# Peeling the last item out of the expert loop on the scalar, vector and tensor engines, with its gate transposes moved to another bank

A Trainium2 kernel in raw Bass, reviewed for correctness before it was run.

## The reference

~~~python
import math
import jax, jax.numpy as jnp
from jax import lax
import numpy as np
D_MODEL = 1024
BATCH = 1
SEQ = 256
DEPTH = 1
N_MEM = 256
N_HEADS_A = 8
HEAD_DIM_A = 64
WIDTH_A = N_HEADS_A * HEAD_DIM_A
DILATED_PATTERNS = ((128, 1), (512, 4), (2048, 16))
N_HEADS_B = 8
QK_NOPE_DIM = 64
QK_ROPE_DIM = 32
V_DIM_B = 64
WIDTH_B = N_HEADS_B * V_DIM_B
Q_LORA_RANK = 256
KV_LORA_RANK = 128
ROPE_THETA = 10000.0
MIX_WIDTH = WIDTH_A + WIDTH_B
IN_PROJ_WIDTH = 3 * WIDTH_A + Q_LORA_RANK + KV_LORA_RANK + QK_ROPE_DIM
NUM_BUCKETS = 32
MAX_DISTANCE = 1024
N_HEADS_MEM = 4
HEAD_DIM_MEM = D_MODEL // N_HEADS_MEM
N_EXPERTS = 32
TOP_K = 4
D_EXPERT = D_MODEL
SWIGLU_LIMIT = 7.0
SWIGLU_ALPHA = 1.702
EXPERT_BLOCK = 256
Q_BLOCK = 128
EPS = 1e-6
NEG_INF = -1e30
kernel_name = "hybrid_dilated_mla_moe_encoder"
def rmsnorm(x, g):
    xf = x.astype(jnp.float32)
    y = xf * lax.rsqrt(jnp.mean(xf * xf, axis=-1, keepdims=True) + EPS)
    return (y * g.astype(jnp.float32)).astype(x.dtype)
def rope_cos_sin(positions):
    inv_freq = ROPE_THETA ** (-jnp.arange(0, QK_ROPE_DIM, 2, dtype=jnp.float32) / QK_ROPE_DIM)
    ang = positions.astype(jnp.float32)[..., None] * inv_freq
    return jnp.cos(ang), jnp.sin(ang)
def apply_rope(x, cos, sin):
    x1, x2 = jnp.split(x.astype(jnp.float32), 2, axis=-1)
    return jnp.concatenate([x1 * cos - x2 * sin, x1 * sin + x2 * cos], axis=-1).astype(x.dtype)
def rel_bucket(rel):
    nb = NUM_BUCKETS // 2
    max_exact = nb // 2
    ret = (rel > 0).astype(jnp.int32) * nb
    n = jnp.abs(rel)
    nf = jnp.maximum(n, max_exact).astype(jnp.float32)
    large = max_exact + (jnp.log(nf / max_exact) / math.log(MAX_DISTANCE / max_exact)
                         * (nb - max_exact)).astype(jnp.int32)
    large = jnp.minimum(large, nb - 1)
    return ret + jnp.where(n < max_exact, n, large)
def dilated_attention(q, k, v, positions, rel_bias):
    b, s = q.shape[:2]
    n_blocks = s // Q_BLOCK
    scale = HEAD_DIM_A ** -0.5
    def block(i):
        q0 = i * Q_BLOCK
        qb = lax.dynamic_slice_in_dim(q, q0, Q_BLOCK, axis=1)
        qpos = lax.dynamic_slice_in_dim(positions, q0, Q_BLOCK, axis=1)
        qidx = q0 + jnp.arange(Q_BLOCK)
        outs, lses = [], []
        for window, dil in DILATED_PATTERNS:
            half = window // (2 * dil)
            offs = jnp.arange(-half, half + 1) * dil
            kidx = qidx[:, None] + offs[None, :]
            valid = (kidx >= 0) & (kidx < s)
            kidx = jnp.clip(kidx, 0, s - 1)
            kg = k[:, kidx]
            vg = v[:, kidx]
            rel = positions[:, kidx] - qpos[:, :, None]
            bias = rel_bias[rel_bucket(rel)]
            sc = (jnp.einsum('bqhd,bqkhd->bqkh', qb, kg).astype(jnp.float32) * scale
                  + bias.astype(jnp.float32))
            sc = jnp.where(valid[None, :, :, None], sc, NEG_INF)
            lse = jax.nn.logsumexp(sc, axis=2)
            p = jnp.exp(sc - lse[:, :, None, :])
            outs.append(jnp.einsum('bqkh,bqkhd->bqhd', p, vg.astype(jnp.float32)))
            lses.append(lse)
        wts = jax.nn.softmax(jnp.stack(lses, axis=0), axis=0)
        o = jnp.sum(wts[..., None] * jnp.stack(outs, axis=0), axis=0)
        return o.astype(q.dtype)
    o = lax.map(block, jnp.arange(n_blocks))
    return o.transpose(1, 0, 2, 3, 4).reshape(b, s, WIDTH_A)
def mla_attention(q_nope, q_pe, k_nope, k_pe, v):
    b, s = q_nope.shape[:2]
    nb = s // Q_BLOCK
    scale = (QK_NOPE_DIM + QK_ROPE_DIM) ** -0.5
    def to_blocks(t):
        return t.reshape(b, nb, Q_BLOCK, *t.shape[2:]).swapaxes(0, 1)
    def block(args):
        qn, qp = args
        sc = (jnp.einsum('bqhd,bkhd->bhqk', qn, k_nope)
              + jnp.einsum('bqhr,bkr->bhqk', qp, k_pe)).astype(jnp.float32) * scale
        p = jax.nn.softmax(sc, axis=-1)
        return jnp.einsum('bhqk,bkhd->bqhd', p.astype(v.dtype), v)
    o = lax.map(block, (to_blocks(q_nope), to_blocks(q_pe)))
    return o.swapaxes(0, 1).reshape(b, s, WIDTH_B)
def hybrid_mixer(xn, positions, cos, sin, w_in, g_q_a, w_q_b, g_kv_a, w_kv_b,
                 rel_bias, g_out_a, g_out_b, w_o):
    b, s, _ = xn.shape
    z = xn @ w_in
    cuts = [WIDTH_A, 2 * WIDTH_A, 3 * WIDTH_A, 3 * WIDTH_A + Q_LORA_RANK,
            3 * WIDTH_A + Q_LORA_RANK + KV_LORA_RANK]
    qa, ka, va, zq, zkv, zkpe = jnp.split(z, cuts, axis=-1)
    shp_a = (b, s, N_HEADS_A, HEAD_DIM_A)
    o_a = dilated_attention(qa.reshape(shp_a), ka.reshape(shp_a), va.reshape(shp_a),
                            positions, rel_bias)
    q = (rmsnorm(zq, g_q_a) @ w_q_b).reshape(b, s, N_HEADS_B, QK_NOPE_DIM + QK_ROPE_DIM)
    q_nope, q_pe = jnp.split(q, [QK_NOPE_DIM], axis=-1)
    q_pe = apply_rope(q_pe, cos[:, :, None, :], sin[:, :, None, :])
    kv = (rmsnorm(zkv, g_kv_a) @ w_kv_b).reshape(b, s, N_HEADS_B, QK_NOPE_DIM + V_DIM_B)
    k_nope, v_b = jnp.split(kv, [QK_NOPE_DIM], axis=-1)
    k_pe = apply_rope(zkpe, cos, sin)
    o_b = mla_attention(q_nope, q_pe, k_nope, k_pe, v_b)
    o = jnp.concatenate([rmsnorm(o_a, g_out_a), rmsnorm(o_b, g_out_b)], axis=-1)
    return o @ w_o
def memory_cross_attention(hn, mem, g_mem, w_mq, w_mkv, w_mo):
    b, s, _ = hn.shape
    m = mem.shape[1]
    q = (hn @ w_mq).reshape(b, s, N_HEADS_MEM, HEAD_DIM_MEM)
    kv = (rmsnorm(mem, g_mem) @ w_mkv).reshape(b, m, 2, N_HEADS_MEM, HEAD_DIM_MEM)
    k, v = kv[:, :, 0], kv[:, :, 1]
    sc = jnp.einsum('bqhd,bmhd->bhqm', q, k).astype(jnp.float32) * HEAD_DIM_MEM ** -0.5
    p = jax.nn.softmax(sc, axis=-1)
    o = jnp.einsum('bhqm,bmhd->bqhd', p.astype(v.dtype), v).reshape(b, s, D_MODEL)
    return o @ w_mo
def moe_ffn(hn, w_router, b_router, w_gate_up, b_gate_up, w_down, b_down):
    b, s, d = hn.shape
    t = b * s
    xt = hn.reshape(t, d)
    logits = (xt @ w_router + b_router).astype(jnp.float32)
    top_val, top_idx = lax.top_k(logits, TOP_K)
    gates = jax.nn.softmax(top_val, axis=-1)
    n_assign = t * TOP_K
    flat_e = top_idx.reshape(-1)
    order = jnp.argsort(flat_e)
    sorted_e = flat_e[order]
    sorted_tok = (order // TOP_K).astype(jnp.int32)
    counts = jnp.bincount(flat_e, length=N_EXPERTS)
    padded = ((counts + EXPERT_BLOCK - 1) // EXPERT_BLOCK) * EXPERT_BLOCK
    ends = jnp.cumsum(padded)
    pad_start = ends - padded
    start = jnp.cumsum(counts) - counts
    dest = pad_start[sorted_e] + (jnp.arange(n_assign) - start[sorted_e])
    n_blk = -(-n_assign // EXPERT_BLOCK) + N_EXPERTS
    m_pad = n_blk * EXPERT_BLOCK
    tok_buf = jnp.zeros((m_pad,), jnp.int32).at[dest].set(sorted_tok)
    gate_buf = jnp.zeros((m_pad,), xt.dtype).at[dest].set(
        gates.reshape(-1)[order].astype(xt.dtype))
    block_expert = jnp.clip(
        jnp.searchsorted(ends, jnp.arange(n_blk) * EXPERT_BLOCK, side='right'),
        0, N_EXPERTS - 1)
    def expert_block(args):
        e, tok = args
        xb = xt[tok]
        gu = xb @ w_gate_up[e] + b_gate_up[e]
        gate, up = jnp.split(gu, 2, axis=-1)
        gate = jnp.minimum(gate, SWIGLU_LIMIT)
        up = jnp.clip(up, -SWIGLU_LIMIT, SWIGLU_LIMIT)
        hmid = (up + 1.0) * (gate * jax.nn.sigmoid(SWIGLU_ALPHA * gate))
        return hmid @ w_down[e] + b_down[e]
    out = lax.map(expert_block, (block_expert, tok_buf.reshape(n_blk, EXPERT_BLOCK)))
    out = out.reshape(m_pad, d) * gate_buf[:, None]
    y = jnp.zeros((t, d), xt.dtype).at[tok_buf].add(out)
    return y.reshape(b, s, d)
def setup_inputs(seed: int = 0) -> dict:
    key = jax.random.key(seed)
    ks = jax.random.split(key, 32)
    f32 = jnp.float32
    L = DEPTH
    def nrm(k, shape, scale):
        return jax.random.normal(k, shape, f32) * scale
    def gain(k, shape):
        return 1.0 + 0.05 * jax.random.normal(k, shape, f32)
    x = nrm(ks[0], (BATCH, SEQ, D_MODEL), 1.0)
    mem = nrm(ks[1], (BATCH, N_MEM, D_MODEL), 1.0)
    positions = (jnp.arange(SEQ, dtype=jnp.int32)[None, :]
                 + jax.random.randint(ks[2], (BATCH, 1), 0, 1024, dtype=jnp.int32))
    return {
        "x": x,
        "mem": mem,
        "positions": positions,
        "g_mix": gain(ks[3], (L, D_MODEL)),
        "w_in": nrm(ks[4], (L, D_MODEL, IN_PROJ_WIDTH), D_MODEL ** -0.5),
        "g_q_a": gain(ks[5], (L, Q_LORA_RANK)),
        "w_q_b": nrm(ks[6], (L, Q_LORA_RANK, N_HEADS_B * (QK_NOPE_DIM + QK_ROPE_DIM)), Q_LORA_RANK ** -0.5),
        "g_kv_a": gain(ks[7], (L, KV_LORA_RANK)),
        "w_kv_b": nrm(ks[8], (L, KV_LORA_RANK, N_HEADS_B * (QK_NOPE_DIM + V_DIM_B)), KV_LORA_RANK ** -0.5),
        "rel_bias": nrm(ks[9], (NUM_BUCKETS, N_HEADS_A), 0.5),
        "g_out_a": gain(ks[10], (L, WIDTH_A)),
        "g_out_b": gain(ks[11], (L, WIDTH_B)),
        "w_o": nrm(ks[12], (L, MIX_WIDTH, D_MODEL), MIX_WIDTH ** -0.5),
        "g_xattn": gain(ks[13], (L, D_MODEL)),
        "g_mem": gain(ks[14], (L, D_MODEL)),
        "w_mq": nrm(ks[15], (L, D_MODEL, D_MODEL), D_MODEL ** -0.5),
        "w_mkv": nrm(ks[16], (L, D_MODEL, 2 * D_MODEL), D_MODEL ** -0.5),
        "w_mo": nrm(ks[17], (L, D_MODEL, D_MODEL), D_MODEL ** -0.5),
        "g_moe": gain(ks[18], (L, D_MODEL)),
        "w_router": nrm(ks[19], (L, D_MODEL, N_EXPERTS), D_MODEL ** -0.5),
        "b_router": nrm(ks[20], (L, N_EXPERTS), 0.01),
        "w_gate_up": nrm(ks[21], (L, N_EXPERTS, D_MODEL, 2 * D_EXPERT), D_MODEL ** -0.5),
        "b_gate_up": nrm(ks[22], (L, N_EXPERTS, 2 * D_EXPERT), 0.02),
        "w_down": nrm(ks[23], (L, N_EXPERTS, D_EXPERT, D_MODEL), D_EXPERT ** -0.5),
        "b_down": nrm(ks[24], (L, N_EXPERTS, D_MODEL), 0.02),
        "g_final": gain(ks[25], (D_MODEL,)),
    }
def reference(x, mem, positions, g_mix, w_in, g_q_a, w_q_b, g_kv_a, w_kv_b, rel_bias,
              g_out_a, g_out_b, w_o, g_xattn, g_mem, w_mq, w_mkv, w_mo, g_moe,
              w_router, b_router, w_gate_up, b_gate_up, w_down, b_down, g_final):
    cos, sin = rope_cos_sin(positions)
    h = x
    for l in range(DEPTH):
        h = h + hybrid_mixer(rmsnorm(h, g_mix[l]), positions, cos, sin, w_in[l], g_q_a[l],
                             w_q_b[l], g_kv_a[l], w_kv_b[l], rel_bias, g_out_a[l],
                             g_out_b[l], w_o[l])
        h = h + memory_cross_attention(rmsnorm(h, g_xattn[l]), mem, g_mem[l], w_mq[l],
                                       w_mkv[l], w_mo[l])
        h = h + moe_ffn(rmsnorm(h, g_moe[l]), w_router[l], b_router[l], w_gate_up[l],
                        b_gate_up[l], w_down[l], b_down[l])
    return rmsnorm(h, g_final)
_drawn_inputs = setup_inputs
def setup_inputs(seed=0):
    import zlib
    import numpy as np
    out = dict(_drawn_inputs(seed))
    spreads = {}
    factors = {'g_xattn': 3.959, 'g_mem': 2.746, 'b_gate_up': 6.829, 'b_down': 7.861, 'b_router': 3.597}
    for name, (base, spread) in spreads.items():
        noise = np.random.default_rng([zlib.crc32(name.encode()), seed]).standard_normal(out[name].shape)
        drawn = base * np.exp(spread * noise) if base else spread * noise
        out[name] = __import__('jax').numpy.asarray(drawn.astype(out[name].dtype))
    for name, factor in factors.items():
        out[name] = (out[name] * factor).astype(out[name].dtype)
    return out
~~~

## The kernel before

This version passed the check below.

Parts that the change does not touch are left out, as marked.

~~~python
import concourse.bass as bass
from concourse import mybir
from contextlib import ExitStack
import numpy as np
P = 128
D = 1024
SEQ = 256
TT = SEQ // P
KC = D // P
HEADS, DH = 8, 64
WA = HEADS * DH
QL, KVL = 256, 128
ROPE, NOPE = 32, 64
DQB = NOPE + ROPE
ZW = 3 * WA + QL + KVL + ROPE
ZN = ZW // 4
MH, MDH = 4, 256
NB = 32
NE, TOPK = 32, 4
BLK = 64
NOVF = SEQ * TOPK // BLK
NITEM = NE + NOVF
ROWS = 2
SLOT = ROWS * 2048
NGU, NDN = KC // ROWS, KC // (2 * ROWS)
NCH = NGU + NDN
NSLOT = 12
LEAD = 2
PAIRED = range(7, 27)
QUARTERED = range(NSLOT, NSLOT + NCH + 2)
LAST_UP, LAST_DOWN = (NE - 1) * NCH + NGU - 1, NE * NCH - 1
EPS = 1e-6
NORMS = ("x", "mem", "z", "o", "h", "h2", "f")
MEANS = {"x": 1, "mem": 2, "z": 3, "o": 4, "h": 5, "h2": 6, "f": 8}
SCALES = {"x": 1, "z": 2, "h": 3, "h2": 4, "f": 6}
BIG = 4096.0
LIMIT, ALPHA = 7.0, 1.702
PATTERNS = ((128, 1), (512, 4), (2048, 16))
LARGE = (8, 15, 27, 50, 91, 166, 305, 559)
FROM = list(range(8)) + list(LARGE)
ORDER = list(range(15, 0, -1)) + [0] + list(range(17, 32))
STEPS = [-1e9] + [1 - FROM[b + 1] for b in range(14, 0, -1)] + [0] + [FROM[b - 16] for b in range(17, 32)]
C_ID = 0
C_UP = C_ID + P
C_IOTA = C_UP + P
C_EXP = C_IOTA + SEQ
C_STEP = C_EXP + NE
C_FREQ = C_STEP + 1
C_MOD = C_FREQ + ROPE // 2
C_ITEM = C_MOD + NE
C_END = C_ITEM + NITEM
G_MIX, G_X, G_MEM, G_MOE, G_OUT, G_QA, G_KVA = 0, 8, 16, 24, 32, 40, 42
G_END = 43
FRONT = 64
EXTRA = 512
# ... lines 56 to 71 left out
def encoder_kernel(nc, x, xT, mem, pos, pos_col, posk, consts, log_counts, w_in, w_q_b, w_kv_b, rel_cur, rel_prev, w_o,
# ... lines 73 to 76 left out
    ALU = mybir.AluOpType
    ACT = mybir.ActivationFunctionType
    X = mybir.AxisListType.X
    ctx = ExitStack()
    with ctx:
        def sb(name, cols, dt=f32):
            return ctx.enter_context(nc.sbuf_tensor(name, [P, cols], dt))
# ... lines 84 to 175 left out
        NL = 4
        NPAIR, NSET = HEADS, 3
# ... lines 178 to 188 left out
        quad = ctx.enter_context(nc.psum_tensor("quad", [P, 2048], f32))
        bank = [quad[:, 512 * i:512 * (i + 1)] for i in range(4)]
        y_banks = ctx.enter_context(nc.psum_tensor("y_banks", [P, 2048], f32))
# ... lines 192 to 209 left out
        S = {n: ctx.enter_context(nc.semaphore(n)) for n in names}
        ld_eighth = [ctx.enter_context(nc.semaphore(f"ld_eighth{k}")) for k in range(KC)]
        ld_mkv = [ctx.enter_context(nc.semaphore(f"ld_mkv{k}")) for k in range(KC)]
        ld_tail = {LAST_UP: ld_eighth[0:4], LAST_DOWN: ld_eighth[4:8]}
        ld_slot = [ctx.enter_context(nc.semaphore(f"ld_slot{i}")) for i in range(NSLOT)]
# ... lines 215 to 239 left out
        NU = 2 * HEADS * TT
# ... lines 241 to 249 left out
        WO_BANKS = (0, 1, 2, 3, 6, 4, 5, 7)
# ... lines 251 to 254 left out
        def _(sp):
# ... lines 256 to 322 left out
            def refill_in_quarters(j, lasts):
                e, c = divmod(j - NSLOT, NCH)
                for q in range(4):
                    if q < 3:
                        sp.wait_ge(S["parts_used"], lasts[e] * 3 * NCH + (3 * c + q + 1))
                    else:
                        slot_free(j, lasts)
                    load_quarter(j, q, ld_slot[j % NSLOT])
            def slot_free(j, lasts):
                e, c = divmod(j - NSLOT, NCH)
                sp.wait_ge(S["chunks_used"], lasts[e] * NCH + (c + 1))
            sp.wait_ge(S["counts_ready"], 1)
            lasts = {0: sp.value_load(last0_i[0:1, :], min_val=0, max_val=NITEM - 1)}
            for e in range(LEAD, NE):
                if e == LEAD + 1:
                    sp.wait_ge(S["ends_ready"], 1)
                if e > LEAD:
                    lasts = {e - LEAD: last_of(e - LEAD)}
# ... lines 341 to 356 left out
            for i, (t, n) in enumerate(((1, 0), (0, 1), (1, 1), (0, 0))):
                if (t, n) == (0, 1):
                    sp.wait_ge(S["fin_pool"], 1)
                else:
                    sp.wait_ge(S["fin_ready"], (1, None, 2, 3)[i])
                sp.dma_start(out[t * P:(t + 1) * P, n * 512:(n + 1) * 512], h[:, t, n * 512:(n + 1) * 512]).then_inc(S["st_out"], 16)
            sp.wait_ge(S["st_out"], 16 * 4)
        @block.scalar
        def _(act):
# ... lines 366 to 391 left out
            for i in range(0, 8, 2):
                act.wait_ge(S["z_mm"], i + 1)
                act.activation(z[:, i // 4, (i % 4) * ZN:(i % 4 + 1) * ZN], bank[i][:, 0:ZN], ACT.Copy,
                               scale=stats_of["x"][3][:, i // 4:i // 4 + 1]).then_inc(S["z_act"], 1)
            act.wait_ge(S["z_act"], 4)
            act.wait_ge(S["z_vec"], 4)
# ... lines 398 to 403 left out
            def mem_keys(j, b):
                act.wait_ge(S["kT_mm"], j + 1)
                act.activation(kT_mem[:, 2 * j:2 * j + 2, :], spl(bank[b][:, :], 2), ACT.Copy).then_inc(S["kT_ready"], 1)
            def mem_values_out(j, b):
                act.wait_ge(S["v_mm"], j + 1)
                t, n = divmod(j, 2)
                act.activation(v_mem[:, t, n * 512:(n + 1) * 512], bank[b][:, :], ACT.Copy).then_inc(S["v_ready"], 1)
            mem_keys(0, 6)
            mem_keys(1, 7)
            act.wait_ge(S["rs_ready"], SCALES["z"])
            for j in range(4):
                act.wait_ge(S["qb_mm"], j + 1)
                t, n = divmod(j, 2)
                act.activation(qb[:, t, n * 384:(n + 1) * 384], bank[j][:, 0:384], ACT.Copy,
                               scale=stats_of["z"][3][:, t:t + 1]).then_inc(S["qb_ready"], 1)
            for j in range(2):
                act.wait_ge(S["aT_mm"], j + 1)
                act.activation(qT_a[:, 2 * j:2 * j + 2, :], spl(bank[j][:, :], 2), ACT.Copy,
                               scale=-DH ** -0.5).then_inc(S["qTa_ready"], 1)
            mem_keys(2, 4)
            mem_keys(3, 5)
            mem_values_out(0, 6)
            mem_values_out(1, 7)
            for j in range(4):
                act.wait_ge(S["q96_mm"], j + 1)
                act.activation(qT96[0:DQB, 2 * j:2 * j + 2, :], spl(bank[j][0:DQB, :], 2), ACT.Copy,
                               scale=DQB ** -0.5).then_inc(S["q96_ready"], 1)
            for j in range(4):
                act.wait_ge(S["k96_mm"], j + 1)
                act.activation(kT96[0:DQB, 2 * j:2 * j + 2, :], spl(bank[4 + j][0:DQB, :], 2), ACT.Copy).then_inc(S["k96_ready"], 1)
            def exponentials(c):
                act.wait_ge(S["s_read"], c + 1)
# ... lines 436 to 444 left out
            def transposed(c):
                act.wait_ge(S["pT_mm"], c + 1)
                if c >= 2:
                    act.wait_ge(S["pv_mm"], c - 1)
                act.activation(probT[:, c % 2, 0, :, :], spl(bank[4][:, :], 2), ACT.Copy).then_inc(S["pT_act"], 1)
            def pair_out(c):
                act.wait_ge(S["pv_mm"], c + 1)
                o = bank[6][:, 0:SEQ]
                act.activation(oT[:, c, :], o, ACT.Copy, scale=gain[:, G_OUT + c:G_OUT + c + 1]).then_inc(S["oT_ready"], 1)
                dst = square_s[:, c % 2, :] if c % 4 else square_sum[:, c // 4, :]
                if c >= 2 and (c - 2) % 4:
# ... lines 456 to 474 left out
            for j in range(4):
                act.wait_ge(S["qm_mm"], j + 1)
                act.activation(qT_m[:, 2 * j:2 * j + 2, :], spl(bank[4 + j][:, :], 2), ACT.Copy,
                               scale=MDH ** -0.5).then_inc(S["qm_ready"], 1)
            def mem_transposed(v):
                act.wait_ge(S["pmT_mm"], v + 1)
                if v >= 2:
                    act.wait_ge(S["om_mm"], v - 1)
                act.activation(probT_m[:, v % 2, :, :], spl(bank[2 + v % 2][:, :], 2), ACT.Copy).then_inc(S["pmT_ready"], 1)
            def mem_out(v):
                act.wait_ge(S["om_mm"], v + 1)
                act.activation(oT_m[:, 2 * v:2 * v + 2, :], spl(bank[4 + v % 2][:, :], 2), ACT.Copy).then_inc(S["om_ready"], 1)
            act.wait_ge(S["rs_ready"], SCALES["h"])
            for u in range(MH * TT):
# ... lines 489 to 491 left out
                act.activation(prob_m[:, u % NL, :], bank[(0, 1, 6, 7)[u % 4]][:, 0:SEQ], ACT.Exp, bias=nm8[:, u:u + 1],
                               scale=stats_of["h"][3][:, u % TT:u % TT + 1],
                               accum_out=dn8[:, u:u + 1]).then_inc(S["em_ready"], 1)
                if u % TT == 1 and u >= 3:
# ... lines 496 to 501 left out
            fetch_table(2, ACT.Sqrt)
            def half_squared(t, n):
                act.wait_ge(S["h2_ready"], 2 * t + n + 1)
                act.activation(square_late[n], h[:, t, n * 512:(n + 1) * 512], ACT.Square, scale=D ** -0.5,
                               accum_out=stats_of["h2"][0][:, 2 * t + n:2 * t + n + 1]).then_inc(S["h2_sq"], 1)
            def token_root(t):
                act.wait_ge(S["ms_ready"], MEANS["h2"] + t)
                act.activation(stats_of["h2"][2][:, t:t + 1], stats_of["h2"][1][:, t:t + 1], ACT.Sqrt).then_inc(S["root_ready"], 1)
            for t in range(TT):
                half_squared(t, 0)
                half_squared(t, 1)
                token_root(t)
            def gathered_copy(w):
                act.wait_ge(S["gathered"], w + 1)
                act.activation(xg_s, bank[2][:, :], ACT.Copy).then_inc(S["xg_copied"], 1)
            act.wait_ge(S["gate_in"], 1)
            for t in range(TT):
                act.activation(eg[:, t, :], top[:, t, 0:TOPK], ACT.Exp, bias=nmax0[:, t:t + 1],
                               accum_out=esum[:, t:t + 1])
                act.activation(ex[:, t, :], lg[:, t, :], ACT.Exp, bias=nmax0[:, t:t + 1]).then_inc(S["gate_e"], 1)
            gathered_copy(0)
            act.wait_ge(S["gtT_mm"], 1)
            act.activation(gT, bank[2][0:NE, 0:SEQ], ACT.Copy).then_inc(S["gtT_ready"], 1)
            act.wait_ge(S["counts_ready"], 1)
            items = act.value_load(items_i[0:1, :], min_val=NE, max_val=NITEM - 1)
            with act.Fori(0, items) as w:
                act.wait_ge(S["gate_ready"], w + 1)
                act.activation(sig_s, gate_s, ACT.Sigmoid, scale=ALPHA).then_inc(S["sig_ready"], 1)
                gathered_copy(w + 1)
                act.wait_ge(S["hid_mm"], w + 1)
                for i in range(2):
                    act.activation(hT[:, 256 * i:256 * (i + 1)], bank[2][:, 256 * i:256 * (i + 1)], ACT.Copy).then_inc(S["hid_ready"], 1)
                act.wait_ge(S["chunks_used"], w * NCH + NCH)
                act.wait_ge(S["scattered"], w + 1)
                act.activation(o_s, bank[3][:, :], ACT.Copy).then_inc(S["out_copied"], 1)
                act.wait_ge(S["gsel_mm"], w + 1)
                act.activation(gsel, bank[2][:, 0:TT * P], ACT.Copy).then_inc(S["gsel_ready"], 1)
            fetch_table(4, ACT.Sqrt)
            ss, ms, y0, rs = stats_of["f"]
            act.wait_ge(S["y_done"], 1)
            act.activation(spare[:, 0:512], bank[4][:, :], ACT.Square, scale=D ** -0.5,
                           accum_out=ss[:, 0:1]).then_inc(S["f_sq"], 1)
            act.wait_ge(S["y_done"], 2)
            act.activation(col_area(0, D), y_banks[:, D:2 * D], ACT.Square, scale=D ** -0.5,
                           accum_out=ss[:, 2:3]).then_inc(S["f_sq"], 1)
            root("f", 2)
            act.wait_ge(S["rs_ready"], SCALES["f"])
            act.activation(h[:, 0, 512:D], bank[5][:, :], ACT.Copy, scale=rs[:, 0:1]).then_inc(S["f_scaled"], 1)
        @block.gpsimd
        def _(pool):
            for c in range(NPAIR):
                if c % 4:
                    pool.wait_ge(S["osq_ready"], c + 1)
                    if c % 4 > 1:
                        pool.wait_ge(S["oss_pool"], sums_through(c - 1))
                    pool.tensor_tensor(square_sum[:, c // 4, :], square_sum[:, c // 4, :], square_s[:, c % 2, :],
                                       ALU.add).then_inc(S["oss_pool"], 1)
            pool.wait_ge(S["wm_mm"], 5)
            pool.memset(o_s, 0.0).then_inc(S["out_copied"], 1)
            pool.memset(gsel, 0.0).then_inc(S["gsel_ready"], 1)
            pool.wait_ge(S["ld_wr"], 32)
            pool.wait_ge(S["f_scaled"], 1)
            pool.tensor_tensor(h[:, 0, 512:D], h[:, 0, 512:D], g_row[:, 512:D], ALU.mult).then_inc(S["fin_pool"], 1)
        @block.vector
        def _(dve):
# ... lines 567 to 594 left out
            for k in range(KC):
                if k == 1:
                    dve.wait_ge(S["ld_xT_lo"], 16)
                if k == KC // 2:
                    dve.wait_ge(S["ld_xT_hi"], 16)
                dve.tensor_scalar(nT[:, k, :], nT[:, k, :], gain[:, G_MIX + k:G_MIX + k + 1], None, ALU.mult).then_inc(S["xT_ready"], 1)
            dve.wait_ge(S["x_sq"], 2)
            mean_square("x", 2, D)
# ... lines 603 to 648 left out
            for t in range(TT):
                dve.tensor_scalar(v_mem[:, t, :], v_mem[:, t, :], rs[:, t:t + 1], None, ALU.mult).then_inc(S["memn_ready"], 1)
            for i in range(1, 8, 2):
                dve.wait_ge(S["z_mm"], i + 1)
                dve.tensor_scalar(z[:, i // 4, (i % 4) * ZN:(i % 4 + 1) * ZN], bank[i][:, 0:ZN],
                                  stats_of["x"][3][:, i // 4:i // 4 + 1], None, ALU.mult).then_inc(S["z_vec"], 1)
            gained(nT, S["mT_mm"], S["mT_ready"], G_MEM, (0, 1, 2, 3))
            dve.wait_ge(S["zT_mm"], 1)
# ... lines 657 to 665 left out
            for j in range(4):
# ... lines 667 to 672 left out
                dve.tensor_scalar(kd[:, 4 * n:4 * n + 4, 0:NOPE], src[:, :, 0:NOPE], r, None, ALU.mult)
                dve.tensor_scalar(vd[:, 4 * n:4 * n + 4, :], src[:, :, NOPE:NOPE + DH], r, None, ALU.mult).then_inc(S["kvb_ready"], 1)
            for j in range(2):
                dve.wait_ge(S["aT_mm"], 3 + j)
# ... lines 677 to 738 left out
            def score_maxima(c):
                dve.wait_ge(S["s_mm"], c + 1)
                dve.tensor_reduce(nmax[:, 4 * c:4 * c + 4], score_banks[:, c % 2, :, :, :].rearrange("p g t k -> p (g t) k"),
                                  X, ALU.max, negate=True).then_inc(S["s_read"], 1)
            def normalise(c):
                dve.wait_ge(S["e_ready"], c + 1)
# ... lines 745 to 809 left out
            def residual(j):
                t, n = divmod(j, 2)
                dve.wait_ge(S["wm_mm"], j + 1 if j < 3 else 5)
                hs = h[:, t, n * 512:(n + 1) * 512]
                dve.tensor_tensor(hs, bank[(0, 1, 6, 7)[j]][:, :], hs, ALU.add).then_inc(S["h2_ready"], 1)
# ... lines 815 to 841 left out
            def choose(e, off):
                for t in range(TT):
                    dve.tensor_scalar(pick[:, t, :], cst[:, bass.ds(off + C_IOTA, BLK)], place_e[:, t, bass.ds(e, 1)],
                                      stats_of["h2"][3][:, t:t + 1], ALU.is_equal, ALU.mult).then_inc(S["pick_ready"], 1)
            def choose_bias(e):
                dve.tensor_copy(bsel[0:96, :], over(cst[0:96, bass.ds(e + C_MOD, 1)], [96, BLK])).then_inc(S["bsel_ready"], 1)
            def gathered_out(w, parts=1):
# ... lines 849 to 851 left out
                for i in range(0, 4, m):
                    dve.tensor_tensor(xgT.rearrange("p (c n s) -> p c n s", c=4, n=2)[:, i:i + m, :, :],
                                      bank[3][:, :].rearrange("p (c n s) -> p c n s", c=4, n=2)[:, i:i + m, :, :],
                                      over(halves[:, i:i + m, :].unsqueeze(3), [P, m, 2, BLK]), ALU.mult).then_inc(S["xg_ready"], 1)
            residual(0)
            residual(1)
# ... lines 858 to 866 left out
            top_experts(1)
            dve.tensor_scalar(nmax0, top[:, :, 0], -1.0, None, ALU.mult).then_inc(S["gate_in"], 1)
            dve.wait_ge(S["rank_mm"], 1)
            link(dve.tensor_tensor(place_e, spl(bank[3][:, 0:2 * NE], 2), unset, ALU.add))
# ... lines 871 to 876 left out
            link(dve.tensor_reduce(total_f, extra, X, ALU.add))
            dve.tensor_scalar(items_i, total_f, float(NE), None, ALU.add)
            dve.tensor_copy(last0_i, extra[:, 0:1])
            dve.tensor_scalar(first_i, extra[:, 0:1], 1.0, None, ALU.add).then_inc(S["counts_ready"], 1)
            dve.wait_ge(S["gate_e"], 2)
            link(dve.reciprocal(ersum, esum))
# ... lines 883 to 885 left out
            gathered_out(0, 2)
            link(dve.tensor_scalar(cum, extra, 1.0, None, ALU.add))
            a, b = cum, cum2
            for s in (1, 2, 4, 8, 16):
# ... lines 890 to 893 left out
            dve.tensor_copy(end_i, ends)
            dve.tensor_scalar(last_i, ends, -1.0, None, ALU.add).then_inc(S["ends_ready"], 1)
            item = cst[:, C_ITEM:C_ITEM + NITEM]
            def item_table(lo, n):
                full, it, part = [P, n, NE], item[:, lo:lo + n], ge_ends[:, 0:n, :]
                eid, beg = eid_f[:, lo:lo + n], beg_f[:, lo:lo + n]
                link(dve.tensor_tensor(part, over(it.unsqueeze(2), full), over(ends.unsqueeze(1), full), ALU.is_ge))
                link(dve.tensor_reduce(eid, part, X, ALU.add))
                link(dve.tensor_tensor(part, part, over(ends.unsqueeze(1), full), ALU.mult))
                link(dve.tensor_reduce(beg, part, X, ALU.max))
                dve.tensor_scalar(eid_i[:, lo:lo + n], eid, float(NE - 1), None, ALU.min)
                link(dve.tensor_tensor(beg, it, beg, ALU.subtract))
                link(dve.tensor_scalar(off_i[:, lo:lo + n], beg, float(BLK), None, ALU.mult))
            def place_gates(w):
                e_now = dve.value_load(eid_i[0:1, bass.ds(w, 1)], min_val=0, max_val=NE - 1)
                off_now = dve.value_load(off_i[0:1, bass.ds(w, 1)], min_val=0, max_val=SEQ - BLK)
                for t in range(TT):
                    ins = dve.tensor_scalar(gtok[:, t, :, :], over(cst[:, bass.ds(off_now + C_IOTA, BLK)].unsqueeze(1), [P, 2, BLK]),
                                            place_e[:, t, bass.ds(e_now, 1)], gates_e[:, t, bass.ds(e_now, 1)], ALU.is_equal,
                                            ALU.mult)
                ins.then_inc(S["gtok_ready"], 1)
            def choose_next(w):
                nxt = w + 1
                e_nxt = dve.value_load(eid_i[0:1, bass.ds(nxt, 1)], min_val=0, max_val=NE - 1)
                off_nxt = dve.value_load(off_i[0:1, bass.ds(nxt, 1)], min_val=0, max_val=SEQ - BLK)
                dve.wait_ge(S["gathered"], w + 1)
                choose(e_nxt, off_nxt)
                dve.wait_ge(S["chunks_used"], w * NCH + 1)
                choose_bias(e_nxt)
            def activated(w):
                dve.wait_ge(S["chunks_used"], w * NCH + NGU)
                dve.tensor_scalar(gate_s, bank[0][:, :], LIMIT, None, ALU.min).then_inc(S["gate_ready"], 1)
                dve.tensor_scalar(up_s, bank[1][:, :], LIMIT, -LIMIT, ALU.min, ALU.max).then_inc(S["up_ready"], 1)
                dve.wait_ge(S["gate_ready"], w + 1)
                dve.wait_ge(S["up_ready"], w + 1)
                dve.scalar_tensor_tensor(up_s, up_s, 1.0, gate_s, ALU.add, ALU.mult).then_inc(S["gu_ready"], 1)
                dve.wait_ge(S["sig_ready"], w + 1)
                dve.wait_ge(S["gu_ready"], w + 1)
                dve.tensor_tensor(h_s, up_s, sig_s, ALU.mult).then_inc(S["hmid_ready"], 1)
            def whole_item(w):
                choose_next(w)
                activated(w)
                gathered_out(w + 1)
                place_gates(w)
            item_table(0, 4)
            dve.wait_ge(S["counts_ready"], 1)
            items = dve.value_load(items_i[0:1, :], min_val=NE, max_val=NITEM - 1)
            whole_item(0)
            dve.wait_ge(S["gsel_mm"], 1)
            for lo, n in ((4, 12), (16, 16), (32, 16)):
                item_table(lo, n)
            with dve.Fori(1, items) as w:
                whole_item(w)
            ss, ms, y0, rs = stats_of["f"]
            def out_scaled(t, n):
                dve.scalar_tensor_tensor(h[:, t, n * 512:(n + 1) * 512], bank[4 + 2 * t + n][:, :], rs[:, t:t + 1],
                                         g_row[:, n * 512:(n + 1) * 512], ALU.mult, ALU.mult).then_inc(S["fin_ready"], 1)
            dve.wait_ge(S["y_done"], 1)
            link(dve.tensor_copy(h[:, 0, 512:D], bank[5][:, :]))
            link(dve.tensor_tensor_reduce(spare[:, 512:D], h[:, 0, 512:D], bank[5][:, :], 1.0 / D, 0.0, ALU.mult, ALU.add,
                                          ss[:, 1:2]))
            dve.wait_ge(S["f_sq"], 1)
            dve.scalar_tensor_tensor(ms[:, 0:1], ss[:, 0:1], EPS, ss[:, 1:2], ALU.add, ALU.add)
            dve.wait_ge(S["f_sq"], 2)
            dve.tensor_scalar(ms[:, 1:2], ss[:, 2:3], EPS, None, ALU.add).then_inc(S["ms_ready"], 1)
            rs = refine("f", 2)
            dve.tensor_copy(mark[:, 0:1], rs[:, 0:1]).then_inc(S["rs_ready"], 1)
            dve.wait_ge(S["ld_wr"], 32)
            out_scaled(1, 0)
            out_scaled(1, 1)
            out_scaled(0, 0)
        @block.tensor
        def _(pe):
            mm = pe.matmul
            def transposes(src, ready, per, done, banks, tiles=range(TT)):
                for t in tiles:
                    if ready:
                        pe.wait_ge(ready, per * (t + 1))
                    for b in range(2):
                        for j in range(4):
                            c = 4 * b + j
                            ins = pe.transpose(bank[banks[2 * t + b]][:, j * P:(j + 1) * P],
                                               src[:, t, c * P:(c + 1) * P], ident)
                        ins.then_inc(done, 1)
            pe.wait_ge(S["warm_ready"], 1)
            for i in range(12):
                mm(bank[7][:, :], warm[:, 0:P], warm[:, :], start=True, stop=True)
            for k in range(KC):
                pe.wait_ge(S["xT_ready"], k + 1)
                pe.wait_ge(ld_eighth[k], 16)
                for t, n in ([(t, n) for n in range(4) for t in range(TT)] if k == 0 else
                             [(t, n) for t in range(TT) for n in range(4)]):
                    if k == 0 and (t, n) == (0, 2):
# ... lines 987 to 997 left out
            for c in range(3):
                for t in range(TT):
                    ins = pe.transpose(bank[4 + c // 2][:, c % 2 * SEQ + t * P:c % 2 * SEQ + (t + 1) * P],
                                       z[:, t, 3 * WA + c * P:3 * WA + (c + 1) * P], ident)
            ins.then_inc(S["zT_mm"], 1)
            def mem_keys(c, b):
# ... lines 1004 to 1028 left out
            for t in range(TT):
                for n in range(2):
                    mm(bank[4 + 2 * t + n][:, :], znT[:, 2, t * P:(t + 1) * P], wkvb[:, n * 512:(n + 1) * 512],
                       start=True, stop=True).then_inc(S["kvb_mm"], 1)
            for c in range(8):
                if c % 2 == 0:
# ... lines 1035 to 1204 left out
            def mem_scores(u):
                hd, t = divmod(u, TT)
                if u < MH:
                    pe.wait_ge(S["qm_ready"], u + 1 if u >= 2 else hd + 1)
                if u in (2, 3):
                    pe.wait_ge(S["qm_ready"], 4)
# ... lines 1211 to 1264 left out
            def residual_in(t, n):
                pe.wait_ge(S["h2_ready"], 2 * t + n + 1)
                mm(bank[4 + 2 * t + n][:, :], ident, h[:, t, n * 512:(n + 1) * 512], start=True, stop=False,
                   skip_group_check=True)
            for j in range(3):
                memory_out(j, range(KC)).then_inc(S["wm_mm"], 1)
# ... lines 1271 to 1285 left out
            pe.wait_ge(S["mask_ready"], 1)
            mm(bank[3][:, 0:32], up_bf[:, :], mask_bf[:, 0, :], start=True, stop=True)
            pe.wait_ge(S["mask_ready"], 2)
            mm(bank[3][:, 32:64], ones_bf[:, :], mask_bf[:, 0, :], start=True, stop=False)
            mm(bank[3][:, 32:64], up_bf[:, :], mask_bf[:, 1, :], start=False, stop=True)
            mm(bank[3][:, 64:96], ones_bf[:, :], mask_bf[:, 0, :], start=True, stop=False)
            mm(bank[3][:, 64:96], ones_bf[:, :], mask_bf[:, 1, :], start=False, stop=True).then_inc(S["rank_mm"], 1)
            def gather(first=False):
                for t in range(TT):
                    if first:
                        pe.wait_ge(S["pick_ready"], t + 1)
                    for n in range(2):
                        ins = mm(bank[2][n * BLK:(n + 1) * BLK, :], pick[:, t, :], h[:, t, n * 512:(n + 1) * 512],
                                 start=(t == 0), stop=(t == TT - 1))
                ins.then_inc(S["gathered"], 1)
            def gathered_columns(w):
                pe.wait_ge(S["xg_copied"], w + 1)
                for c in range(4):
                    ins = pe.transpose(bank[3][:, c * P:(c + 1) * P], xg_s[:, c * P:(c + 1) * P], ident)
                ins.then_inc(S["xgT_mm"], 1)
            def scatter(tiles=range(TT), last=False):
                for t in tiles:
                    for n in range(2):
                        lo = n * BLK
                        ins = mm(bank[4 + 2 * t + n][:, :], gsel[lo:lo + BLK, t * P:(t + 1) * P], o_s[lo:lo + BLK, :],
                                 start=False, stop=last, skip_group_check=True)
                return ins
            def biases(w):
                pe.wait_ge(S["bsel_ready"], w + 1)
                for n in range(4):
                    lo = n % 2 * BLK
                    mm(bank[n // 2][lo:lo + BLK, :], bsel[0:96, :], bgu[0:96, n * 512:(n + 1) * 512], start=True, stop=False)
            def chunk_in(j):
                if pair_second(j):
                    j -= 1
                if j not in ld_tail:
                    pe.wait_ge(ld_slot[j % NSLOT], 16 * (loads_before(j) + pieces(j)))
            def quarter_in(j, q):
                if j in ld_tail:
                    pe.wait_ge(ld_tail[j][q], 32)
            def item(w, j):
                pe.wait_ge(S["xg_ready"], w + 1)
                for k in range(KC):
                    if k == 2:
                        pe.wait_ge(S["xg_ready"], w + 2)
                    if k % ROWS == 0:
                        chunk_in(j + k // ROWS)
                    for n in range(4):
                        if n % 2 == 0:
                            quarter_in(j + k // ROWS, k % ROWS * 2 + n // 2)
                        lo = n % 2 * BLK
                        ins = mm(bank[n // 2][lo:lo + BLK, :], xgT[:, k % 4 * P + k // 4 * BLK:k % 4 * P + k // 4 * BLK + BLK],
                                 up_rows(j, k)[:, n * 512:(n + 1) * 512], start=False, stop=(k == KC - 1))
                        if j < LEAD * NCH and n % 2 and 2 * (k % ROWS) + n // 2 < 3:
                            ins.then_inc(S["parts_used"], 1)
                    if k % ROWS == ROWS - 1:
                        ins.then_inc(S["chunks_used"], 1)
                pe.wait_ge(S["gsel_ready"], w + 1)
                pe.wait_ge(S["pick_ready"], w * TT + 2 * TT)
                gather()
                pe.wait_ge(S["out_copied"], w + 1)
                scatter().then_inc(S["scattered"], 1)
                gathered_columns(w + 1)
                pe.wait_ge(S["hmid_ready"], w + 1)
                for c in range(4):
                    ins = pe.transpose(bank[2][:, c * P:(c + 1) * P], h_s[:, c * P:(c + 1) * P], ident)
                ins.then_inc(S["hid_mm"], 1)
                biases(w + 1)
                pe.wait_ge(S["xg_ready"], w + 3)
                for f in range(KC):
                    if f in (0, 2):
                        pe.wait_ge(S["hid_ready"], w * 2 + (f // 2 + 1))
                    if f % (2 * ROWS) == 0:
                        chunk_in(j + NGU + f // (2 * ROWS))
                    quarter_in(j + NGU + f // (2 * ROWS), f % (2 * ROWS))
                    lhs = hT[:, f % 4 * P + f // 4 * BLK:f % 4 * P + f // 4 * BLK + BLK]
                    for n in range(2):
                        ins = mm(bank[3][n * BLK:(n + 1) * BLK, :], lhs,
                                 down_rows(j, f)[:, n * 512:(n + 1) * 512], start=(f == 0), stop=(f == KC - 1))
                    if j < LEAD * NCH and f % (2 * ROWS) < 2 * ROWS - 1:
                        ins.then_inc(S["parts_used"], 1)
                    if f % (2 * ROWS) == 2 * ROWS - 1:
                        ins.then_inc(S["chunks_used"], 1)
                pe.wait_ge(S["gtok_ready"], w + 1)
                for t in range(TT):
                    ins = pe.transpose(bank[2][:, t * P:(t + 1) * P], gtok[:, t, :, :].rearrange("p n s -> p (n s)"), ident)
                ins.then_inc(S["gsel_mm"], 1)
            def end_of(e):
                return pe.value_load(end_i[0:1, e:e + 1], min_val=1, max_val=NITEM - 1)
            residual_in(1, 1)
            gather(first=True)
            pe.wait_ge(S["counts_ready"], 1)
            first = pe.value_load(first_i[0:1, :], min_val=1, max_val=NITEM - 1)
            gathered_columns(0)
            pe.wait_ge(S["gates_ready"], 2)
            for t in range(TT):
                ins = pe.transpose(bank[2][0:NE, t * P:(t + 1) * P], gates_e[:, t, :], ident)
            ins.then_inc(S["gtT_mm"], 1)
            biases(0)
            pe.wait_ge(S["gtT_ready"], 1)
            with pe.Fori(0, first) as w:
                item(w, 0)
            def down_biases():
                pe.wait_ge(S["gtT_ready"], 1)
                pe.wait_ge(S["ld_late"], 64)
                for t in range(TT):
                    for n in range(2):
                        ins = mm(bank[4 + 2 * t + n][:, :], gT[:, t * P:(t + 1) * P], bdn[:, n * 512:(n + 1) * 512],
                                 start=False, stop=False, skip_group_check=True)
            pe.wait_ge(S["ends_ready"], 1)
            for e in range(1, NE):
                if e == NE // 2:
                    down_biases()
                with pe.Fori(end_of(e - 1), end_of(e)) as w:
                    item(w, e * NCH)
            items = end_of(NE - 1)
            pe.wait_ge(S["out_copied"], items + 1)
            pe.wait_ge(S["gsel_ready"], items + 1)
            for t in range(TT):
                scatter((t,), last=True).then_inc(S["y_done"], 1)
def kernel(x, mem, positions, g_mix, w_in, g_q_a, w_q_b, g_kv_a, w_kv_b, rel_bias, g_out_a, g_out_b, w_o,
           g_xattn, g_mem, w_mq, w_mkv, w_mo, g_moe, w_router, b_router, w_gate_up, b_gate_up, w_down,
           b_down, g_final):
    import concourse.bacc as bacc
    from concourse.bass_utils import run_bass_kernel_spmd
    def cols(g):
        return np.asarray(g).reshape(-1, P).T
    def by_partition(w, chunks):
        w = np.asarray(w)
        return w.reshape(NE, chunks, -1, P, w.shape[-1]).transpose(0, 1, 3, 2, 4).reshape(NE, chunks, P, -1)
    def by_column(a):
        return a.T.reshape(KC, P, SEQ).transpose(1, 0, 2).reshape(P, KC * SEQ)
    pos = np.ascontiguousarray(np.asarray(positions)[0])
    rel = np.asarray(rel_bias)
    rel_cur = np.concatenate([rel[ORDER], rel[:1]])
    rel_prev = np.concatenate([np.zeros((1, HEADS), rel.dtype), rel[ORDER]])
    consts, log_counts = shape_constants()
    gains = np.concatenate([cols(g_mix), cols(g_xattn), cols(g_mem), cols(g_moe), cols(g_out_a),
                            cols(g_out_b), cols(g_q_a), cols(g_kv_a)], axis=1)
    ins = {
        "x": np.asarray(x)[0], "xT": np.concatenate([gains, by_column(np.asarray(x)[0])], axis=1), "mem": np.asarray(mem)[0], "pos": pos, "pos_col": pos.reshape(TT, P).T,
        "posk": np.repeat(pos.reshape(SEQ // 4, 4).T, NB, axis=0),
        "consts": consts, "log_counts": log_counts,
        "w_in": w_in[0], "w_q_b": w_q_b[0], "w_kv_b": w_kv_b[0],
        "rel_cur": np.tile(rel_cur, (P // NB, 1)), "rel_prev": np.tile(rel_prev, (P // NB, 1)),
# ... lines 1431 to 1433 left out
    }
    nc = bacc.Bacc("TRN2", target_bir_lowering=False, num_devices=1, dynamic_dma_scratch_size=1024)
    arrays, args = {}, []
    for name, a in ins.items():
        a = np.ascontiguousarray(a)
        arrays[f"in_{name}"] = a
        args.append(nc.dram_tensor(f"in_{name}", a.shape, mybir.dt.from_np(a.dtype), kind="ExternalInput").ap())
    args.append(nc.dram_tensor("out", (SEQ, D), mybir.dt.float32, kind="ExternalOutput").ap())
# ... lines 1442 to 1445 left out
~~~

## The change

The expert loop prepares item `w + 1` while it computes item `w`, and on the last trip that preparation is wasted. The change runs the loops up to `final = last_i[NE - 1]` and writes the last item out separately, without the gather, column transposes, bias matmuls and pick work for an item that does not exist. In that last item the gate selection is built early, transposed into bank 0 (free by then) and copied to `gsel` before the down projection ends. That leaves less work after the last down chunk.

~~~diff
--- before.py
+++ after.py
@@ -522,21 +522,35 @@
             gathered_copy(0)
             act.wait_ge(S["gtT_mm"], 1)
             act.activation(gT, bank[2][0:NE, 0:SEQ], ACT.Copy).then_inc(S["gtT_ready"], 1)
             act.wait_ge(S["counts_ready"], 1)
-            items = act.value_load(items_i[0:1, :], min_val=NE, max_val=NITEM - 1)
-            with act.Fori(0, items) as w:
-                act.wait_ge(S["gate_ready"], w + 1)
-                act.activation(sig_s, gate_s, ACT.Sigmoid, scale=ALPHA).then_inc(S["sig_ready"], 1)
-                gathered_copy(w + 1)
+            def activations_out(w):
                 act.wait_ge(S["hid_mm"], w + 1)
                 for i in range(2):
                     act.activation(hT[:, 256 * i:256 * (i + 1)], bank[2][:, 256 * i:256 * (i + 1)], ACT.Copy).then_inc(S["hid_ready"], 1)
+            def gates_out(w, b):
+                act.wait_ge(S["gsel_mm"], w + 1)
+                act.activation(gsel, bank[b][:, 0:TT * P], ACT.Copy).then_inc(S["gsel_ready"], 1)
+            def sigmoid(w):
+                act.wait_ge(S["gate_ready"], w + 1)
+                act.activation(sig_s, gate_s, ACT.Sigmoid, scale=ALPHA).then_inc(S["sig_ready"], 1)
+            def down_out(w):
                 act.wait_ge(S["chunks_used"], w * NCH + NCH)
+                act.activation(o_s, bank[3][:, :], ACT.Copy).then_inc(S["out_copied"], 1)
+            act.wait_ge(S["ends_ready"], 1)
+            final = act.value_load(last_i[0:1, NE - 1:NE], min_val=NE - 1, max_val=NITEM - 1)
+            with act.Fori(0, final) as w:
+                sigmoid(w)
+                gathered_copy(w + 1)
+                activations_out(w)
                 act.wait_ge(S["scattered"], w + 1)
-                act.activation(o_s, bank[3][:, :], ACT.Copy).then_inc(S["out_copied"], 1)
-                act.wait_ge(S["gsel_mm"], w + 1)
-                act.activation(gsel, bank[2][:, 0:TT * P], ACT.Copy).then_inc(S["gsel_ready"], 1)
+                down_out(w)
+                gates_out(w, 2)
+            sigmoid(final)
+            activations_out(final)
+            act.wait_ge(S["scattered"], final + 1)
+            gates_out(final, 0)
+            down_out(final)
             fetch_table(4, ACT.Sqrt)
             ss, ms, y0, rs = stats_of["f"]
             act.wait_ge(S["y_done"], 1)
             act.activation(spare[:, 0:512], bank[4][:, :], ACT.Square, scale=D ** -0.5,
@@ -936,15 +950,17 @@
                 gathered_out(w + 1)
                 place_gates(w)
             item_table(0, 4)
             dve.wait_ge(S["counts_ready"], 1)
-            items = dve.value_load(items_i[0:1, :], min_val=NE, max_val=NITEM - 1)
             whole_item(0)
             dve.wait_ge(S["gsel_mm"], 1)
             for lo, n in ((4, 12), (16, 16), (32, 16)):
                 item_table(lo, n)
-            with dve.Fori(1, items) as w:
+            final = dve.value_load(last_i[0:1, NE - 1:NE], min_val=NE - 1, max_val=NITEM - 1)
+            with dve.Fori(1, final) as w:
                 whole_item(w)
+            place_gates(final)
+            activated(final)
             ss, ms, y0, rs = stats_of["f"]
             def out_scaled(t, n):
                 dve.scalar_tensor_tensor(h[:, t, n * 512:(n + 1) * 512], bank[4 + 2 * t + n][:, :], rs[:, t:t + 1],
                                          g_row[:, n * 512:(n + 1) * 512], ALU.mult, ALU.mult).then_inc(S["fin_ready"], 1)
@@ -1322,9 +1338,9 @@
                     pe.wait_ge(ld_slot[j % NSLOT], 16 * (loads_before(j) + pieces(j)))
             def quarter_in(j, q):
                 if j in ld_tail:
                     pe.wait_ge(ld_tail[j][q], 32)
-            def item(w, j):
+            def item(w, j, last=False):
                 pe.wait_ge(S["xg_ready"], w + 1)
                 for k in range(KC):
                     if k == 2:
                         pe.wait_ge(S["xg_ready"], w + 2)
@@ -1340,19 +1356,24 @@
                             ins.then_inc(S["parts_used"], 1)
                     if k % ROWS == ROWS - 1:
                         ins.then_inc(S["chunks_used"], 1)
                 pe.wait_ge(S["gsel_ready"], w + 1)
-                pe.wait_ge(S["pick_ready"], w * TT + 2 * TT)
-                gather()
+                if not last:
+                    pe.wait_ge(S["pick_ready"], w * TT + 2 * TT)
+                    gather()
                 pe.wait_ge(S["out_copied"], w + 1)
                 scatter().then_inc(S["scattered"], 1)
-                gathered_columns(w + 1)
+                if not last:
+                    gathered_columns(w + 1)
                 pe.wait_ge(S["hmid_ready"], w + 1)
                 for c in range(4):
                     ins = pe.transpose(bank[2][:, c * P:(c + 1) * P], h_s[:, c * P:(c + 1) * P], ident)
                 ins.then_inc(S["hid_mm"], 1)
-                biases(w + 1)
-                pe.wait_ge(S["xg_ready"], w + 3)
+                if last:
+                    gates_transposed(w, 0)
+                else:
+                    biases(w + 1)
+                    pe.wait_ge(S["xg_ready"], w + 3)
                 for f in range(KC):
                     if f in (0, 2):
                         pe.wait_ge(S["hid_ready"], w * 2 + (f // 2 + 1))
                     if f % (2 * ROWS) == 0:
@@ -1365,11 +1386,14 @@
                     if j < LEAD * NCH and f % (2 * ROWS) < 2 * ROWS - 1:
                         ins.then_inc(S["parts_used"], 1)
                     if f % (2 * ROWS) == 2 * ROWS - 1:
                         ins.then_inc(S["chunks_used"], 1)
+                if not last:
+                    gates_transposed(w, 2)
+            def gates_transposed(w, b):
                 pe.wait_ge(S["gtok_ready"], w + 1)
                 for t in range(TT):
-                    ins = pe.transpose(bank[2][:, t * P:(t + 1) * P], gtok[:, t, :, :].rearrange("p n s -> p (n s)"), ident)
+                    ins = pe.transpose(bank[b][:, t * P:(t + 1) * P], gtok[:, t, :, :].rearrange("p n s -> p (n s)"), ident)
                 ins.then_inc(S["gsel_mm"], 1)
             def end_of(e):
                 return pe.value_load(end_i[0:1, e:e + 1], min_val=1, max_val=NITEM - 1)
             residual_in(1, 1)
@@ -1395,13 +1419,14 @@
             pe.wait_ge(S["ends_ready"], 1)
             for e in range(1, NE):
                 if e == NE // 2:
                     down_biases()
-                with pe.Fori(end_of(e - 1), end_of(e)) as w:
+                final = pe.value_load(last_i[0:1, e:e + 1], min_val=0, max_val=NITEM - 1) if e == NE - 1 else None
+                with pe.Fori(end_of(e - 1), end_of(e) if e < NE - 1 else final) as w:
                     item(w, e * NCH)
-            items = end_of(NE - 1)
-            pe.wait_ge(S["out_copied"], items + 1)
-            pe.wait_ge(S["gsel_ready"], items + 1)
+            item(final, (NE - 1) * NCH, last=True)
+            pe.wait_ge(S["out_copied"], final + 2)
+            pe.wait_ge(S["gsel_ready"], final + 2)
             for t in range(TT):
                 scatter((t,), last=True).then_inc(S["y_done"], 1)
 def kernel(x, mem, positions, g_mix, w_in, g_q_a, w_q_b, g_kv_a, w_kv_b, rel_bias, g_out_a, g_out_b, w_o,
            g_xattn, g_mem, w_mq, w_mkv, w_mo, g_moe, w_router, b_router, w_gate_up, b_gate_up, w_down,
~~~

## The check

The check is the build for the chip, then a run in the instruction-level simulator with its race detector on. The run must end, and the outputs must be finite and agree with the reference within bounds. The ways it can end:

A. it passes
B. a data race: two accesses to the same memory (SBUF, PSUM or DRAM) that nothing orders, a PSUM bank conflict among them
C. a semaphore race: a wait that different increments can meet, or an increment or clear that is not ordered with a wait and can change what the wait sees
D. deadlock or hang: instructions wait on each other for ever, whether the build finds the cycle, the simulator stops, or the run times out
E. NaN or inf turns up in an output or on the way
F. wrong values: finite, but they differ from the reference by more than the check allows
G. a read of memory that was never written or still holds another tile's data, or an access out of bounds
H. the build refuses the kernel: no space, an operand or instruction that the hardware rules do not allow, or a check of the builder such as low-precision accumulation
I. the chip stops the program with an error

## The review, before the run

**Trip counts.** `last_i` is `ends - 1`, so `final` is the index of the last item and is at least 31. ACT runs 0..final-1 and then the tail. DVE runs item 0, then 1..final-1, then the tail. PE runs expert 31's loop to `final` and then `item(final, ..., last=True)`. Each item is processed once per engine when expert 31 has more than one item. PE's `Fori(end_of(30), final)` has an empty range when expert 31 has a single item. That is new, and safe if the loop tests before its body.

**`gtok`, the place of least trust.** It is one buffer, `gtok[:, t, :, :]`, with no index by item. DVE writes it in `place_gates(w)`. PE reads it in `gates_transposed(w, ...)`, which for ordinary items comes after the whole down loop.
- PE's read follows DVE's write through `pe.wait_ge(S["gtok_ready"], w + 1)`.
- The reverse order, DVE's next write after PE's read, has no wait of its own in `place_gates`. It came from position. In `whole_item(w)`, `activated(w)` first waits for `chunks_used >= w * NCH + NGU`, which PE reaches only inside item `w`, after the transposes of item `w - 1`.

The tail calls `place_gates(final)` before `activated(final)`. Take final = 40:
- DVE leaves the loop after `whole_item(39)`, whose last acts are `gathered_out(40)` and `place_gates(39)`. This brings `gtok_ready` to 40.
- The newest PE progress DVE has seen is `gathered_columns(40)`, in the middle of item 39.
- DVE then runs `place_gates(40)` with only value loads in between, and overwrites `gtok`.
- PE still has the `h_s` transposes, `biases(40)` and 16 down matmuls before it reaches `gates_transposed(39, 2)`. There it waits for `gtok_ready >= 40`, which is already met.

Nothing orders PE's read of item 39's `gtok` with DVE's write for item 40. A wait on `gsel_mm >= final` before the call would do so, and none is there. The write probably lands first, so item 39's outputs would also be scattered with item 40's gates.

**Bank 0 in the tail.** PE writes the transposes after `hmid_ready >= final + 1`. By then DVE has read bank 0 into `gate_s`, and no bias matmul for a next item is pending. ACT reads bank 0 after `gsel_mm >= final + 1`, while PE writes bank 3. The skill's "PSUM" page makes the bank and quadrant the unit of conflict, and these are different banks. Safe.

**Bank 2.** The `gsel_ready >= w + 1` wait stays, so the `h_s` transposes follow ACT's read of the previous gates. Safe.

**Bank 3.** The dropped `xg_ready >= w + 3` wait guarded DVE's read of the next item's columns, which no longer exist. `out_copied >= final + 1` covers ACT's last read. Safe.

**`gsel` and `o_s`.** ACT waits for `scattered >= final + 1` before writing either. The final scatters wait for `final + 2`: one pool memset plus final + 1 copies. The counts agree.

**`xg_ready`.** It gets two increments for item 0 and one for each later item. Item `final` needs final + 2, which `gathered_out(final)` supplies. Safe.

**Deadlock.** ACT now waits for `ends_ready` before its loop. Everything DVE needs from ACT by then (`gate_e`, and the first gathered copy through PE) comes earlier in ACT's program. In the tail, `place_gates(final)` waits for nothing and `activated(final)` waits for PE's up chunks, its own results and ACT's `sig_ready`. No cycle when expert 31 has more than one item.

**`last_i` read on DVE.** The skill's "VectorE: DVE Perf Modes" page says a same-engine read after write needs a semaphore. Several linked instructions and semaphore waits follow the `last_i` write before the load, as for `eid_i`. ACT waits for `ends_ready` explicitly. Safe.

**Build and numerics.** `gates_transposed` is defined after `item` but before any call. Shapes are unchanged, and register expressions in waits were already used. No new arithmetic.

Chances: A 5%, B 75%, C 2%, D 4%, E 1%, F 11%, G 1%, H 1%, I 0%.

Forecast: B

## The result

The version failed with a data race.

~~~text
RaceCondition: Single-core race (core 0)
WRITE(work) without proper synchronization with prior op WRITE(work) which is DVE instruction #674, but this WRITE is only synchronized with DVE instructions through #671.
Prior Instruction I-2271 : DVE TensorScalarPtr out=[dt.float32@work_set+1600:[[4672, 128], [1, 128]]] in=[dt.float32@cst_set:R[DVE_tmp_2276][[641, 128], [0, 2], [1, 64]], dt.float32@work_set:R[DVE_tmp_2282][[4672, 128], [1, 1]], dt.float32@work_set:R[DVE_tmp_2288][[4672, 128], [1, 1]]] op0=AluOpType.is_equal reverse0=False op1=AluOpType.mult reverse1=False apply_transpose=False is_tensor_scalar_addr=False is_scalar_tensor_tensor=False is_tensor_tensor_scan=False negate_second_output=False 
Current Instruction I-2335 : DVE TensorScalarPtr out=[dt.float32@work_set+1600:[[4672, 128], [1, 128]]] in=[dt.float32@cst_set:R[DVE_tmp_2340][[641, 128], [0, 2], [1, 64]], dt.float32@work_set:R[DVE_tmp_2346][[4672, 128], [1, 1]], dt.float32@work_set:R[DVE_tmp_2352][[4672, 128], [1, 1]]] op0=AluOpType.is_equal reverse0=False op1=AluOpType.mult reverse1=False apply_transpose=False is_tensor_scalar_addr=False is_scalar_tensor_tensor=False is_tensor_tensor_scan=False negate_second_output=False 
~~~

## Why

**The pair.** Both printed instructions are DVE `TensorScalarPtr` writes of 128 elements per partition at `work_set+1600`. Each takes a `cst` slice repeated twice (`[0, 2], [1, 64]`) and two `[P, 1]` scalars, with `is_equal` then `mult`. In the printed code only `place_gates` has that form; `choose` writes 64 columns. So the buffer is `gtok[:, t, :, :]`, which has no index by item.

**Which two calls.** The instruction ids differ, so these are two places in the program and not two trips of one loop body. `place_gates` is traced three times: in `whole_item(0)`, in the `Fori(1, final)` body, and in the tail. After item 0 stands `dve.wait_ge(S["gsel_mm"], 1)`, which PE raises only after waiting for item 0's `gtok`. The unordered pair is the loop's last trip, w = final - 1, and the tail's `place_gates(final)`.

**The arithmetic of #674 and #671.** The end of `whole_item(w)` issues, in order, `gate_s`, `up_s`, the `scalar_tensor_tensor` that raises `gu_ready`, `h_s`, one multiply in `gathered_out`, and the two `gtok` writes. DVE's last wait on its own results is `dve.wait_ge(S["gu_ready"], w + 1)`.

If #671 is that `scalar_tensor_tensor`, then `h_s` is #672, the multiply #673 and the first `gtok` write #674. This fits the message, provided value loads are not counted and `gathered_out` issues one multiply there; the line that sets its step is left out. `gathered_out` takes DVE no further: it follows PE's `gathered_columns(w + 1)`, which comes before `pe.wait_ge(S["hmid_ready"], w + 1)`.

**The cause.** The tail has

`place_gates(final)`
`activated(final)`

In `whole_item` the order is reversed. There, `activated(w)` begins with `dve.wait_ge(S["chunks_used"], w * NCH + NGU)`. PE raises that count inside item w, after item w - 1's `gates_transposed`, which itself waits for `gtok_ready`. That wait told DVE both that its older write had landed and that PE had read it. So did an earlier one in `choose_next(w)`, `dve.wait_ge(S["chunks_used"], w * NCH + 1)`, which PE also meets inside item w. The tail leaves `choose_next` out and calls `place_gates(final)` before `activated(final)`, so neither wait stands before the write.

The same gap leaves PE's read in `gates_transposed(w, 2)` for w = final - 1 unordered with the tail's write. The checker stopped at the write against the write, which it met first.

**Repair.** None is shown. A small one is `dve.wait_ge(S["gsel_mm"], final)` before `place_gates(final)` (not run). Item final - 1 brings `gsel_mm` to final, after PE waited for `gtok_ready >= final` and finished its transposes, so both conflicts are ordered. By the code, this would cure the fault and do more than quiet the message.

It should not hang. To reach that increment PE needs from DVE only what `whole_item(final - 1)` has already issued. The gates are still built during the last item's up projection.

Calling `activated(final)` before `place_gates(final)` would order both conflicts too (not run), but the gates would be built later.

The gather and biases skipped on PE, the move to bank 0 and the new order on ACT have no part in this fault. The pick work skipped on DVE has a part, since the wait in `choose_next` went with it.

**Not settled.** The run stopped at its first report. Whether another fault lies behind it, and whether the outputs then agree, is not shown.

## On a chip

The code says it would probably do harm: PE still has down matmuls to issue before it reads item final - 1's `gtok`, and DVE has only value loads before it overwrites it, so that item's output would be scattered with the last item's gates. Nothing shown says that the reported pair, two writes by one engine to the same bytes, would do harm by itself; the harm rests on PE's unordered read, and none of it was run.

## The review in hindsight

The review was right in letter, buffer and call. The deciding step was to ask what had held DVE's next write back: "It came from position", meaning the `chunks_used` wait in `activated`, which the tail's order puts after `place_gates(final)`.

Two gaps remain. It named one of the waits that were lost: `choose_next` held an earlier `chunks_used` wait that also ordered `gtok`, and the tail leaves it out. It also named only PE's read against DVE's write, while the tool first reported DVE's write against DVE's earlier write. The same trace would have shown this: DVE's last wait on its own work before the tail is `gu_ready`, which comes before `h_s`, the `xgT` multiply and both `gtok` writes. The proposed wait, `gsel_mm >= final`, covers both pairs, because PE waits for `gtok_ready` before it raises `gsel_mm`.

## What to carry to other kernels

When a loop's last trip is peeled and its steps are left out or put in another order, list for each buffer without an item index every wait that used to stand between its use in one trip and its next write. Such a wait may sit inside a neighbouring step and serve another buffer, as in `choose_next` and `activated`; leaving that step out, or moving a write ahead of it, can drop the order. Check the same engine's earlier write as well as other engines' reads, since the race detector reports two DVE writes to the same bytes when no wait or explicit drain covers the first.
